# Issue order of the score matmuls for the two heads of a differential-attention pair

A Trainium2 kernel in Tile, reviewed for correctness before it was run.

## The reference

~~~python
import math
import jax, jax.numpy as jnp
from jax import lax
import numpy as np
D_MODEL = 1024
BATCH = 1
SEQ = 256
DEPTH = 1
CHUNK = 64
MEM_LEN = 256
Q_BLOCK = 128
EPS = 1e-6
RET_HEADS = 4
RET_DK = D_MODEL // RET_HEADS
RET_DV = 2 * RET_DK
RET_THETA_BASE = 10000.0
DIFF_HEADS = 8
DIFF_DK = D_MODEL // (2 * DIFF_HEADS)
DIFF_DV = 2 * DIFF_DK
ROPE_THETA = 500000.0
ROT_DIM = DIFF_DK // 4
LAMBDA_INIT_SCALE = 0.1
MEM_HEADS = 4
MEM_DH = D_MODEL // MEM_HEADS
D_FF = 2816
N_BRANCHES = 3
RET_QK_W = RET_HEADS * RET_DK
RET_V_W = RET_HEADS * RET_DV
DIFF_QK_W = DIFF_HEADS * 2 * DIFF_DK
DIFF_V_W = DIFF_HEADS * DIFF_DV
MEM_Q_W = MEM_HEADS * MEM_DH
GATE_W = N_BRANCHES * D_MODEL
IN_SPLITS = (RET_QK_W, RET_QK_W, RET_V_W, RET_V_W, DIFF_QK_W, DIFF_QK_W, DIFF_V_W, MEM_Q_W, GATE_W)
D_IN = int(sum(IN_SPLITS))
IN_OFFSETS = tuple(int(o) for o in np.cumsum(IN_SPLITS)[:-1])
kernel_name = "hybrid_retention_diffattn_memory_macaron"
def _rms(x, w=None):
    xf = x.astype(jnp.float32)
    y = xf * lax.rsqrt(jnp.mean(xf * xf, axis=-1, keepdims=True) + EPS)
    if w is not None:
        y = y * w.astype(jnp.float32)
    return y.astype(x.dtype)
def _swiglu(h, wg, wu, wd):
    return (jax.nn.silu(h @ wg) * (h @ wu)) @ wd
def _rope_partial(x, cos, sin):
    x1 = x[..., :ROT_DIM // 2]
    x2 = x[..., ROT_DIM // 2:ROT_DIM]
    return jnp.concatenate([x1 * cos - x2 * sin, x2 * cos + x1 * sin, x[..., ROT_DIM:]], axis=-1)
def _rot_interleaved(x, cos, sin):
    xe = x[..., 0::2]
    xo = x[..., 1::2]
    return jnp.stack([xe * cos - xo * sin, xo * cos + xe * sin], axis=-1).reshape(x.shape)
def _retention(q, k, v):
    B, S = q.shape[0], q.shape[1]
    N = S // CHUNK
    dt = v.dtype
    log_g = jnp.log(1.0 - 2.0 ** (-5.0 - jnp.arange(RET_HEADS, dtype=jnp.float32)))
    idx = jnp.arange(CHUNK, dtype=jnp.float32)
    d_intra = jnp.exp(log_g[:, None, None] * jnp.abs(idx[:, None] - idx[None, :])).astype(dt)
    q_dec = jnp.exp(log_g[:, None] * (idx[None, :] + 1.0)).astype(dt)
    k_dec = jnp.exp(log_g[:, None] * (CHUNK - 1.0 - idx[None, :])).astype(dt)
    c_dec = jnp.exp(log_g * CHUNK).astype(dt)
    def to_chunks(t):
        return t.reshape(B, N, CHUNK, RET_HEADS, t.shape[-1]).transpose(1, 0, 3, 2, 4)
    qc, kc, vc = to_chunks(q), to_chunks(k), to_chunks(v)
    scores = jnp.einsum('nbhcd,nbhed->nbhce', qc, kc) * d_intra
    o_intra = jnp.einsum('nbhce,nbhef->nbhcf', scores, vc)
    def step(state, xs):
        qn, kn, vn = xs
        o = jnp.einsum('bhcd,bhde->bhce', qn * q_dec[None, :, :, None], state)
        state = state * c_dec[None, :, None, None] + jnp.einsum(
            'bhcd,bhce->bhde', kn * k_dec[None, :, :, None], vn)
        return state, o
    s0 = jnp.zeros((B, RET_HEADS, RET_DK, RET_DV), dt)
    _, o_inter = lax.scan(step, s0, (qc, kc, vc))
    o = (o_intra + o_inter).transpose(1, 0, 3, 2, 4)
    return o.reshape(B, S, RET_HEADS, RET_DV)
def _diff_attention(q, k, v, lam):
    S = q.shape[1]
    scale = 1.0 / math.sqrt(DIFF_DK)
    q = q.transpose(0, 2, 3, 1, 4)
    k = k.transpose(0, 2, 3, 1, 4)
    v = v.transpose(0, 2, 1, 3)
    chunk_id = jnp.arange(S) // CHUNK
    outs = []
    for i in range(S // Q_BLOCK):
        q0, q1 = i * Q_BLOCK, (i + 1) * Q_BLOCK
        s = jnp.einsum('bhrqd,bhrkd->bhrqk', q[:, :, :, q0:q1], k[:, :, :, :q1]).astype(jnp.float32) * scale
        mask = chunk_id[q0:q1, None] >= chunk_id[None, :q1]
        p = jax.nn.softmax(jnp.where(mask, s, -jnp.inf), axis=-1)
        a = p[:, :, 0] - lam * p[:, :, 1]
        outs.append(jnp.einsum('bhqk,bhkd->bhqd', a.astype(v.dtype), v[:, :, :q1]))
    return jnp.concatenate(outs, axis=2).transpose(0, 2, 1, 3)
def _mem_attention(q, k, v):
    s = jnp.einsum('bshd,bmhd->bhsm', q, k).astype(jnp.float32) * (1.0 / math.sqrt(MEM_DH))
    p = jax.nn.softmax(s, axis=-1)
    return jnp.einsum('bhsm,bmhd->bshd', p.astype(v.dtype), v)
def setup_inputs(seed: int = 0) -> dict:
    key = jax.random.key(seed)
    ks = jax.random.split(key, 32)
    f32 = jnp.float32
    L = DEPTH
    def w(k, shape, fan_in):
        return jax.random.normal(k, shape, f32) * (fan_in ** -0.5)
    def gain(k, shape):
        return 1.0 + 0.05 * jax.random.normal(k, shape, f32)
    offset = jax.random.randint(ks[2], (BATCH, 1), 0, 64) * CHUNK
    positions = (offset + jnp.arange(SEQ)[None, :]).astype(jnp.int32)
    return {
        "x": jax.random.normal(ks[0], (BATCH, SEQ, D_MODEL), f32),
        "mem": jax.random.normal(ks[1], (BATCH, MEM_LEN, D_MODEL), f32),
        "positions": positions,
        "ffn1_norm": gain(ks[3], (L, D_MODEL)),
        "ffn1_w_gate": w(ks[4], (L, D_MODEL, D_FF), D_MODEL),
        "ffn1_w_up": w(ks[5], (L, D_MODEL, D_FF), D_MODEL),
        "ffn1_w_down": w(ks[6], (L, D_FF, D_MODEL), D_FF),
        "mix_norm": gain(ks[7], (L, D_MODEL)),
        "w_in": w(ks[8], (L, D_MODEL, D_IN), D_MODEL),
        "b_gate": 0.01 * jax.random.normal(ks[9], (L, GATE_W), f32),
        "ret_w_o": w(ks[10], (L, RET_V_W, D_MODEL), RET_V_W),
        "diff_q_norm": gain(ks[11], (L, DIFF_DK)),
        "diff_k_norm": gain(ks[12], (L, DIFF_DK)),
        "diff_lambda_q1": LAMBDA_INIT_SCALE * jax.random.normal(ks[13], (L, DIFF_DK), f32),
        "diff_lambda_k1": LAMBDA_INIT_SCALE * jax.random.normal(ks[14], (L, DIFF_DK), f32),
        "diff_lambda_q2": LAMBDA_INIT_SCALE * jax.random.normal(ks[15], (L, DIFF_DK), f32),
        "diff_lambda_k2": LAMBDA_INIT_SCALE * jax.random.normal(ks[16], (L, DIFF_DK), f32),
        "diff_subln": gain(ks[17], (L, DIFF_DV)),
        "diff_w_o": w(ks[18], (L, DIFF_V_W, D_MODEL), DIFF_V_W),
        "mem_norm": gain(ks[19], (L, D_MODEL)),
        "mem_w_kv": w(ks[20], (L, D_MODEL, 2 * MEM_Q_W), D_MODEL),
        "mem_q_norm": gain(ks[21], (L, MEM_DH)),
        "mem_k_norm": gain(ks[22], (L, MEM_DH)),
        "mem_w_o": w(ks[23], (L, MEM_Q_W, D_MODEL), MEM_Q_W),
        "w_out": w(ks[24], (L, D_MODEL, D_MODEL), D_MODEL),
        "ffn2_norm": gain(ks[25], (L, D_MODEL)),
        "ffn2_w_gate": w(ks[26], (L, D_MODEL, D_FF), D_MODEL),
        "ffn2_w_up": w(ks[27], (L, D_MODEL, D_FF), D_MODEL),
        "ffn2_w_down": w(ks[28], (L, D_FF, D_MODEL), D_FF),
        "final_norm": gain(ks[29], (L, D_MODEL)),
    }
def reference(x, mem, positions, ffn1_norm, ffn1_w_gate, ffn1_w_up, ffn1_w_down, mix_norm, w_in, b_gate,
              ret_w_o, diff_q_norm, diff_k_norm, diff_lambda_q1, diff_lambda_k1, diff_lambda_q2,
              diff_lambda_k2, diff_subln, diff_w_o, mem_norm, mem_w_kv, mem_q_norm, mem_k_norm, mem_w_o,
              w_out, ffn2_norm, ffn2_w_gate, ffn2_w_up, ffn2_w_down, final_norm):
    B, S = x.shape[0], x.shape[1]
    M = mem.shape[1]
    dt = x.dtype
    pos = positions.astype(jnp.float32)[..., None]
    ret_inv = 1.0 / (RET_THETA_BASE ** jnp.linspace(0.0, 1.0, RET_DK // 2, dtype=jnp.float32))
    ret_ang = pos * ret_inv
    r_cos = jnp.cos(ret_ang)[:, :, None, :].astype(dt)
    r_sin = jnp.sin(ret_ang)[:, :, None, :].astype(dt)
    rope_inv = 1.0 / (ROPE_THETA ** (jnp.arange(0, ROT_DIM, 2, dtype=jnp.float32) / ROT_DIM))
    d_ang = pos * rope_inv
    d_cos = jnp.cos(d_ang)[:, :, None, None, :].astype(dt)
    d_sin = jnp.sin(d_ang)[:, :, None, None, :].astype(dt)
    for l in range(DEPTH):
        x = x + 0.5 * _swiglu(_rms(x, ffn1_norm[l]), ffn1_w_gate[l], ffn1_w_up[l], ffn1_w_down[l])
        h = _rms(x, mix_norm[l])
        rq, rk, rv, rg, dq, dk, dv, mq, gates = jnp.split(h @ w_in[l], IN_OFFSETS, axis=-1)
        rq = _rot_interleaved(rq.reshape(B, S, RET_HEADS, RET_DK), r_cos, r_sin)
        rk = _rot_interleaved(rk.reshape(B, S, RET_HEADS, RET_DK), r_cos, r_sin) * (RET_DK ** -0.5)
        ro = _retention(rq, rk, rv.reshape(B, S, RET_HEADS, RET_DV))
        ro = _rms(ro).reshape(B, S, RET_V_W) * jax.nn.silu(rg)
        ret_out = ro @ ret_w_o[l]
        dq = _rope_partial(_rms(dq.reshape(B, S, DIFF_HEADS, 2, DIFF_DK), diff_q_norm[l]), d_cos, d_sin)
        dk = _rope_partial(_rms(dk.reshape(B, S, DIFF_HEADS, 2, DIFF_DK), diff_k_norm[l]), d_cos, d_sin)
        lam_init = 0.8 - 0.6 * math.exp(-0.3 * l)
        lam = (jnp.exp(jnp.sum(diff_lambda_q1[l].astype(jnp.float32) * diff_lambda_k1[l].astype(jnp.float32)))
               - jnp.exp(jnp.sum(diff_lambda_q2[l].astype(jnp.float32) * diff_lambda_k2[l].astype(jnp.float32)))
               + lam_init)
        do = _diff_attention(dq, dk, dv.reshape(B, S, DIFF_HEADS, DIFF_DV), lam)
        do = _rms(do, diff_subln[l]) * (1.0 - lam_init)
        diff_out = do.reshape(B, S, DIFF_V_W) @ diff_w_o[l]
        mk, mv = jnp.split(_rms(mem, mem_norm[l]) @ mem_w_kv[l], 2, axis=-1)
        mq = _rms(mq.reshape(B, S, MEM_HEADS, MEM_DH), mem_q_norm[l])
        mk = _rms(mk.reshape(B, M, MEM_HEADS, MEM_DH), mem_k_norm[l])
        mo = _mem_attention(mq, mk, mv.reshape(B, M, MEM_HEADS, MEM_DH))
        mem_out = mo.reshape(B, S, MEM_Q_W) @ mem_w_o[l]
        g = jax.nn.sigmoid(gates + b_gate[l]).reshape(B, S, N_BRANCHES, D_MODEL)
        merged = g[:, :, 0] * ret_out + g[:, :, 1] * diff_out + g[:, :, 2] * mem_out
        x = x + merged @ w_out[l]
        x = x + 0.5 * _swiglu(_rms(x, ffn2_norm[l]), ffn2_w_gate[l], ffn2_w_up[l], ffn2_w_down[l])
        x = _rms(x, final_norm[l])
    return x
_drawn_inputs = setup_inputs
def setup_inputs(seed=0):
    import zlib
    import numpy as np
    out = dict(_drawn_inputs(seed))
    spreads = {}
    factors = {'b_gate': 8.0,
     'diff_q_norm': 3.075,
     'diff_k_norm': 3.424,
     'diff_lambda_q1': 2.727,
     'diff_lambda_k1': 4.131,
     'diff_lambda_q2': 2.686,
     'diff_lambda_k2': 3.719,
     'diff_subln': 10.292,
     'mem_norm': 8.0,
     'mem_q_norm': 8.0,
     'mem_k_norm': 8.0,
     'ffn2_norm': 3.157}
    for name, (base, spread) in spreads.items():
        noise = np.random.default_rng([zlib.crc32(name.encode()), seed]).standard_normal(out[name].shape)
        drawn = base * np.exp(spread * noise) if base else spread * noise
        out[name] = __import__('jax').numpy.asarray(drawn.astype(out[name].dtype))
    for name, factor in factors.items():
        out[name] = (out[name] * factor).astype(out[name].dtype)
    return out
~~~

## The kernel before

This version passed the check below.

~~~python
import math
from contextlib import ExitStack, nullcontext
import numpy as np
import concourse.bass as bass
import concourse.tile as tile
from concourse import mybir
from concourse.masks import make_identity
from concourse._compat import with_exitstack
F32 = mybir.dt.float32
F32R = mybir.dt.float32r
I32 = mybir.dt.int32
AF = mybir.ActivationFunctionType
ALU = mybir.AluOpType
AX = mybir.AxisListType.X
PSUM = bass.MemoryType.PSUM
P = 128
D = 1024
S = 256
NT = S // P
KT = D // P
FF = 2816
NPAIR = FF // 256
EPS = 1e-6
RH, RDK, RDV = 4, 256, 512
DH, DDK, DDV = 8, 64, 128
MH, MDH = 4, 256
ROT = 16
CHUNK = 64
LAM_INIT = 0.8 - 0.6 * math.exp(-0.0)
O_RQ, O_RK, O_RV, O_RG = 0, 1024, 2048, 4096
O_DQ, O_DK, O_DV, O_MQ, O_G = 6144, 7168, 8192, 9216, 10240
NEG = -1e30
LEAD = S + 1 + 512
WARM = 10
MAGIC = 12582912.0
TWO_PI = 2.0 * math.pi
def _pieces():
    out, rest = [], TWO_PI
    for step in (2.0 ** -8, 2.0 ** -19, 2.0 ** -30):
        c = math.floor(rest / step) * step
        out.append(c)
        rest -= c
    out.append(rest)
    return out
C1, C2, C3, C4 = _pieces()
@with_exitstack
def layer_kernel(ctx, tc, a):
    nc = tc.nc
    V, A, G, T = nc.vector, nc.scalar, nc.gpsimd, nc.tensor
    keep = tc.keep_in_program_order
    cp = ctx.enter_context(tc.tile_pool(name="cp", bufs=1))
    gp = ctx.enter_context(tc.tile_pool(name="gp", bufs=12))
    wp = ctx.enter_context(tc.tile_pool(name="wp", bufs=3))
    tp = ctx.enter_context(tc.tile_pool(name="tp", bufs=14))
    sp = ctx.enter_context(tc.tile_pool(name="sp", bufs=24))
    pp = ctx.enter_context(tc.tile_pool(name="pp", bufs=4, space=PSUM))
    cnt = [0]
    def nm(s):
        cnt[0] += 1
        return f"{s}_{cnt[0]}"
    def big(shape, dt=F32, n="g"):
        return gp.tile([P] + shape, dt, tag="g", name=nm(n))
    def mid(shape, dt=F32, n="t"):
        return tp.tile([P] + shape, dt, tag="t", name=nm(n))
    def small(n, nme="s"):
        return sp.tile([P, n], F32, tag="s", name=nm(nme))
    def const(shape, n, dt=F32):
        return cp.tile([P] + shape, dt, tag=n, name=n)
    def psj(shape):
        return pp.tile([P] + shape, F32, tag="pj", name=nm("pj"))
    def psa(shape):
        return pp.tile([P] + shape, F32, tag="at", name=nm("at"))
    lanes = []
    def tick():
        for lane in list(lanes):
            if next(lane, None) is None:
                lanes.remove(lane)
    def start(*gens):
        def chain():
            for g in gens:
                for _ in g:
                    yield 1
        lanes.append(chain())
    def finish():
        while lanes:
            tick()
    def wchunk(w, k0, kt, n0, n, deint=False, parts=1):
        shape = [kt, n]
        raw = wp.tile([P] + shape, F32, tag="raw", name=nm("raw"))
        hi = wp.tile([P] + shape, F32R, tag="hi", name=nm("hi"))
        lo = wp.tile([P] + shape, F32R, tag="lo", name=nm("lo"))
        src = w[k0 * P:(k0 + kt) * P, n0:n0 + n].rearrange("(k p) n -> p k n", p=P)
        step = kt // parts
        for q in range(parts):
            c = slice(q * step, (q + 1) * step)
            nc.sync.dma_start(raw[:, c, :], src[:, c, :])
        for q in range(parts):
            c = slice(q * step, (q + 1) * step)
            rv, hv, lv = raw[:, c, :], hi[:, c, :], lo[:, c, :]
            hb = hv.bitcast(F32)
            if deint:
                rv = rv.rearrange("p k (i e) -> p k e i", e=2)
                hv, lv, hb = (v.rearrange("p k (e i) -> p k e i", e=2) for v in (hv, lv, hb))
            A.copy(hv, rv)
            h = step // 2
            for e in (slice(0, h), slice(h, step)):
                V.tensor_sub(lv[:, e], rv[:, e], hb[:, e])
        return hi, lo
    class Pair:
        def __init__(self, n):
            self.t = [big([KT // 2, 2, S], F32R, n) for _ in range(2)]
        def both(self, k):
            return self.t[k // 4][:, k % 4, :, :]
        def part(self, i, k0, k1):
            return self.t[k0 // 4][:, k0 % 4:(k1 - 1) % 4 + 1, i, :]
        def hi(self, k0, k1):
            return self.part(0, k0, k1)
        def lo(self, k0, k1):
            return self.part(1, k0, k1)
        def h(self, k):
            return self.t[k // 4][:, k % 4, 0, :]
        def l(self, k):
            return self.t[k // 4][:, k % 4, 1, :]
    def mm_s(ps, w, xT, ks=(0, KT), first=True, last=True, turns=True):
        hi, lo = w
        k0, k1 = ks
        def upper(nt):
            for k in range(k0, k1):
                T.matmul(ps[nt], hi[:, k, nt * P:(nt + 1) * P], xT.both(k), start=(first and k == k0), stop=False,
                         skip_group_check=True)
        def lower(nt):
            for k in range(k0, k1):
                T.matmul(ps[nt][:, 0, :], lo[:, k, nt * P:(nt + 1) * P], xT.h(k), start=False,
                         stop=(last and k == k1 - 1), skip_group_check=True)
        for f, nt in ((upper, 0), (lower, 0), (upper, 1), (lower, 1)) if turns else (
                (upper, 0), (upper, 1), (lower, 0), (lower, 1)):
            f(nt)
    def joined(ps):
        o = mid([2, S], F32, "jo")
        for nt in range(2):
            A.copy(o[:, nt, :], ps[nt][:, 1, :])
            V.tensor_add(o[:, nt, :], ps[nt][:, 0, :], o[:, nt, :])
        return o
    def mm_b(ps, w, xT, t, k0, kt, first, last, c0=0, n=512):
        hi, lo = w
        tk = slice(t * P, (t + 1) * P)
        c = slice(c0, c0 + n)
        for k in range(kt):
            T.matmul(ps, xT.h(k0 + k)[:, tk], hi[:, k, c], start=(first and k == 0), stop=False)
            T.matmul(ps, xT.l(k0 + k)[:, tk], hi[:, k, c], start=False, stop=False)
        for k in range(kt):
            T.matmul(ps, xT.h(k0 + k)[:, tk], lo[:, k, c], start=False, stop=(last and k == kt - 1))
    def mm3(o, terms):
        n = 3 * len(terms)
        i = 0
        for ah, al, bh, bl in terms:
            for l, r in ((ah, bh), (ah, bl), (al, bh)):
                T.matmul(o, l, r, start=(i == 0), stop=(i == n - 1))
                i += 1
    def proj_b(w, n0, xT):
        ps = [psj([512]) for _ in range(NT)]
        for half in range(2):
            wc = wchunk(w, half * 4, 4, n0, 512)
            for t in range(NT):
                mm_b(ps[t], wc, xT, t, half * 4, 4, half == 0, half == 1)
            if half == 0:
                tick()
        return ps
    def proj_s(w, n0, xT, deint=False, alloc=None):
        ps = [(alloc or psj)([2, S]) for _ in range(2)]
        wc = wchunk(w, 0, KT, n0, 256, deint)
        mm_s(ps, wc, xT, turns=alloc is not None)
        return joined(ps)
    st = {}
    expo = const([8], "expo")
    def pow_rstd(ms, n, out=None):
        r = small(n, "rstd") if out is None else out
        G.tensor_tensor(r, ms, expo[:, :n], ALU.pow)
        return r
    def rstd_of(ss, n, count, out=None):
        ms = small(n, "ms")
        V.tensor_scalar(ms, ss, 1.0 / count, EPS, ALU.mult, ALU.add)
        return pow_rstd(ms, n, out)
    def rows_to_free(r, alloc):
        dg = mid([NT, P], F32, "dg")
        ps = alloc([S])
        for t in range(NT):
            st["dg"] = V.tensor_scalar_mul(dg[:, t, :], ident, r[:, t:t + 1]).ins
            keep(T.matmul(ps[:, t * P:(t + 1) * P], ones, dg[:, t, :], start=True, stop=True))
        rb = mid([S], F32, "rb")
        V.tensor_copy(rb, ps)
        return rb
    def split_gain(src, col, hi, lo):
        i = A.activation(hi, src, AF.Copy, scale=col)
        return i, V.scalar_tensor_tensor(lo, src, col, hi.bitcast(F32), ALU.mult, ALU.subtract)
    NCOL = a["cols"].shape[1]
    vcol = const([NCOL], "vcol")
    A.preload_act_table(AF.Silu)
    G_MQ, G_MK, G_SUB, G_DQ, G_MIX, G_MEM, G_F2 = 0, 2, 4, 5, 7, 15, 23
    def col(i):
        return vcol[:, i:i + 1]
    ident = const([P], "ident")
    ones = const([P], "ones")
    def transpose(out, in_):
        T.transpose(out, in_, ident)
    lead = [big([2, LEAD], F32, "lead") for _ in range(KT // 2)]
    lsrc = a["lead"].rearrange("p (k c) -> p k c", c=LEAD)
    cut = S + 1 + 256
    nc.sync.dma_start(lead[0][:, 0, 0:cut], lsrc[:, 0, 0:cut])
    nc.sync.dma_start(lead[0].rearrange("p k c -> p (k c)")[:, cut:], a["lead"][:, cut:2 * LEAD])
    for k in (2, 3):
        nc.sync.dma_start(lead[1][:, k - 2, :], lsrc[:, k, :])
    for q in (2, 3):
        nc.sync.dma_start(lead[q], lsrc[:, 2 * q:2 * q + 2, :])
    V.memset(ones, 1.0)
    V.memset(expo, -0.5)
    warm = psa([P])
    for i in range(WARM):
        T.matmul(warm, ones, ones, start=True, stop=True)
    make_identity(nc, ident)
    def split_rows(xr, g0):
        p = Pair("xp")
        for k in range(KT):
            split_gain(xr[:, k, :], col(g0 + k), p.h(k), p.l(k))
        return p
    class Hidden:
        def __init__(self, hi, lo):
            self.hi, self.lo = hi, lo
        def h(self, k):
            return self.hi[:, k, :]
        def l(self, k):
            return self.lo[:, k, :]
    def ffn(xT, w, rb, hooks, first, alloc, end=None):
        wg, wu, wd = w
        acc = []
        state = {}
        def hidden(sg, av):
            rv = state["rb"].unsqueeze(1).broadcast_to([P, 2, S])
            V.tensor_mul(sg, sg, rv)
            A.activation(sg, sg, AF.Silu)
            V.tensor_mul(av, av, sg)
            ah = mid([2, S], F32R, "ah")
            al = mid([2, S], F32R, "al")
            A.copy(ah, av)
            V.tensor_sub(al, av, ah.bitcast(F32))
            return Hidden(ah, al)
        def gate_up(j, alloc=None):
            return proj_s(wg, j * 256, xT, alloc=alloc), proj_s(wu, j * 256, xT, alloc=alloc)
        raw = [first, gate_up(1, alloc)]
        state["rb"] = rb()
        ready = [hidden(*p) for p in raw]
        for j in range(NPAIR):
            aT = ready.pop(0)
            if j in hooks:
                hooks[j]()
            if j == 0:
                with tc.issue_after(st["dg"]):
                    ready.append(hidden(*gate_up(j + 2)))
            elif j + 2 < NPAIR:
                ready.append(hidden(*gate_up(j + 2)))
            wc = wchunk(wd, 2 * j, 2, 0, D)
            if j == 0:
                acc = [[psa([512]) for _ in range(2)] for _ in range(NT)]
            if end and j == NPAIR - 2:
                held = wc, aT
                continue
            if end and j == NPAIR - 1:
                for t, c0, n in end:
                    ps = acc[t][c0 // 512][:, 0:n] if c0 % 512 == 0 else psj([n])
                    fresh = c0 % 512 != 0
                    mm_b(ps, *held, t, 0, 2, fresh, False, c0, n)
                    mm_b(ps, wc, aT, t, 0, 2, False, True, c0, n)
                acc.append(ps)
                continue
            for t in range(NT):
                for hf in range(2):
                    mm_b(acc[t][hf], wc, aT, t, 0, 2, j == 0, j == NPAIR - 1, hf * 512)
        return acc
    def resid(x, acc, t, hf, scale=0.5):
        c = slice(hf * 512, (hf + 1) * 512)
        return V.scalar_tensor_tensor(x[:, t, c], acc[t][hf], scale, x[:, t, c], ALU.mult, ALU.add)
    rows = const([288], "rows")
    gqk = const([2], "gqk")
    nlam = const([1], "nlam")
    cosT = const([2, S], "cosT")
    sinT = const([2, S], "sinT")
    dtab = const([NT, 2, 2, ROT], "dtab")
    rinv = const([1], "rinv")
    dinv = const([8], "dinv")
    dgain = rows[:, 0:32].rearrange("p (i d) -> p i d", d=ROT)
    lamr = rows[:, 32:288].rearrange("p (i d) -> p i d", d=DDK)
    def vcols():
        keep(G.dma_start(vcol, a["cols"]))
        keep(V.tensor_scalar_mul(col(G_SUB), col(G_SUB), 1.0 - LAM_INIT))
        keep(V.memset(vcol[0:ROT, G_DQ:G_DQ + 2], 1.0))
        keep(V.memset(vcol[64:64 + ROT, G_DQ:G_DQ + 2], 1.0))
        keep(V.tensor_mul(gqk, vcol[:, G_MQ:G_MQ + 2], vcol[:, G_MK:G_MK + 2]))
    def sincos(ang, n, cos_out, sin_out):
        n0 = mid([n], F32, "n0")
        n1 = mid([n], F32, "n1")
        n2 = mid([n], F32, "n2")
        def turns():
            V.tensor_scalar(n0, ang, 1.0 / TWO_PI, MAGIC, ALU.mult, ALU.add)
            V.tensor_scalar_sub(n0, n0, MAGIC)
        def take(*terms):
            for m, c in terms:
                V.scalar_tensor_tensor(ang, m, -c, ang, ALU.mult, ALU.add)
        turns()
        V.tensor_scalar_add(n2, n0, MAGIC * 2.0 ** 20)
        V.tensor_scalar_sub(n2, n2, MAGIC * 2.0 ** 20)
        V.tensor_sub(n0, n0, n2)
        V.tensor_scalar_add(n1, n0, MAGIC * 2.0 ** 12)
        V.tensor_scalar_sub(n1, n1, MAGIC * 2.0 ** 12)
        take((n2, C1), (n2, C2), (n1, C1), (n1, C2), (n2, C3))
        turns()
        take((n0, C1), (n0, C2), (n1, C3), (n2, C4), (n0, C3), (n1, C4), (n0, C4))
        turns()
        take((n0, C1), (n0, C2), (n0, C3 + C4))
        lim = 3.1415925
        V.tensor_scalar(ang, ang, lim, -lim, ALU.min, ALU.max)
        A.activation(sin_out, ang, AF.Sin)
        V.tensor_scalar_mul(n0, ang, -1.0)
        V.tensor_max(ang, ang, n0)
        V.tensor_scalar(ang, ang, -1.0, math.pi / 2, ALU.mult, ALU.add)
        A.activation(cos_out, ang, AF.Sin)
    def tables_ret():
        pi = mid([S], I32, "pi")
        keep(G.dma_start(pi, a["positions"].partition_broadcast(P)))
        keep(G.dma_start(rinv, a["c_rinv"]))
        keep(G.dma_start(dinv, a["c_dinv"].partition_broadcast(P)))
        keep(G.dma_start(rows[:, 0:288], a["rows"].partition_broadcast(P)))
        ang = mid([S], F32, "ang")
        V.tensor_copy(ang, pi)
        V.tensor_scalar_mul(ang, ang, rinv)
        sincos(ang, S, cosT[:, 0, :], sinT[:, 0, :])
        V.tensor_copy(cosT[:, 1, :], cosT[:, 0, :])
        V.tensor_scalar_mul(sinT[:, 1, :], sinT[:, 0, :], -1.0)
    def tables_diff():
        pc = small(2, "pc")
        pci = const([2], "pci", I32)
        keep(G.dma_start(pci, a["positions"].rearrange("(t p) -> p t", p=P)))
        V.tensor_copy(pc, pci)
        ang2 = small(16, "ang2")
        for t in range(NT):
            V.tensor_scalar_mul(ang2[:, t * 8:(t + 1) * 8], dinv, pc[:, t:t + 1])
        cs = small(16, "cs")
        sn = small(16, "sn")
        sincos(ang2, 16, cs, sn)
        for t in range(NT):
            for i in range(2):
                c8 = cs[:, t * 8:(t + 1) * 8]
                s8 = sn[:, t * 8:(t + 1) * 8]
                V.tensor_mul(dtab[:, t, i, 0, 0:8], c8, dgain[:, i, 0:8])
                V.tensor_mul(dtab[:, t, i, 0, 8:16], c8, dgain[:, i, 8:16])
                V.scalar_tensor_tensor(dtab[:, t, i, 1, 0:8], s8, -1.0, dgain[:, i, 8:16], ALU.mult, ALU.mult)
                V.tensor_mul(dtab[:, t, i, 1, 8:16], s8, dgain[:, i, 0:8])
    def lam():
        pr = mid([2, DDK], F32, "pr")
        V.tensor_mul(pr, lamr[:, 0:4:2, :], lamr[:, 1:4:2, :])
        sm = small(2, "sm")
        V.reduce_sum(sm, pr, axis=AX)
        A.activation(sm, sm, AF.Exp)
        V.tensor_sub(nlam, sm[:, 1:2], sm[:, 0:1])
        V.tensor_scalar_add(nlam, nlam, -LAM_INIT)
    x = big([NT, D], F32, "x")
    def first_ffn1():
        pg, pu = ([psa([2, S]) for _ in range(2)] for _ in range(2))
        xT = Pair("xp")
        w = [[wp.tile([P, KT // 2, 512], F32R, tag=n, name=nm(n)) for n in ("hi", "lo")] for _ in range(2)]
        def split_w(k, c):
            hi, lo = (v[:, k % 4, c] for v in w[k // 4])
            raw = lead[k // 2][:, k % 2, S + 1:][:, c]
            keep(A.copy(hi, raw))
            keep(V.tensor_sub(lo, raw, hi.bitcast(F32)))
        def mm(ps, k, c0):
            hi, lo = (v[:, k % 4, c0:c0 + 256] for v in w[k // 4])
            for nt in range(2):
                T.matmul(ps[nt], hi[:, nt * P:(nt + 1) * P], xT.both(k), start=(k == 0), stop=False,
                         skip_group_check=True)
            for nt in range(2):
                T.matmul(ps[nt][:, 0, :], lo[:, nt * P:(nt + 1) * P], xT.h(k), start=False, stop=(k == KT - 1),
                         skip_group_check=True)
        for k in range(KT):
            blk = lead[k // 2][:, k % 2, :]
            for i in split_gain(blk[:, 0:S], blk[:, S:S + 1], xT.h(k), xT.l(k)):
                keep(i)
            for c in ((slice(0, 256), slice(256, 512)) if k == 0 else (slice(0, 512),)):
                split_w(k, c)
            mm(pg, k, 0)
            mm(pu, k, 256)
        st["xT"] = xT
        return joined(pg), joined(pu)
    def stats1():
        xv = a["x"].rearrange("(t p) d -> p t d", p=P)
        for t in range(NT):
            nc.sync.dma_start(x[:, t, :], xv[:, t, :])
        return token_rstd(psa, "half1")
    def token_rstd(alloc, name, behind=None):
        ss = small(NT, "ss")
        j = big([NT, D], F32, "sq")
        with tc.issue_after(behind) if behind else nullcontext():
            for t in range(NT):
                A.activation(j[:, t, :], x[:, t, :], AF.Square, accum_out=ss[:, t:t + 1])
        r = rstd_of(ss, NT, D)
        rb = rows_to_free(r, alloc)
        st[name] = const([NT], name)
        V.tensor_scalar_mul(st[name], r, 0.5)
        return rb
    def mem_load():
        mt = big([KT, S], F32, "memT")
        nc.sync.dma_start(mt, a["memT"].rearrange("(k p) t -> p k t", p=P))
        m = big([NT, D], F32, "mem")
        nc.sync.dma_start(m, a["mem"].rearrange("(t p) d -> p t d", p=P))
        st["mem"], st["mt"] = m, mt
    def mem_norm():
        m = st["mem"]
        ss = small(NT, "ss")
        for t in range(NT):
            A.activation(m[:, t, :], m[:, t, :], AF.Square, accum_out=ss[:, t:t + 1])
        memr = const([NT], "memr")
        rstd_of(ss, NT, D, out=memr)
        memr2 = const([NT], "memr2")
        V.tensor_mul(memr2, memr, memr)
        st["memr"], st["memr2"] = memr, memr2
        st["memT"] = split_rows(st["mt"], G_MEM)
    hooks = {1: vcols, 2: tables_ret, 3: tables_diff, 5: mem_load, 7: mem_norm}
    w1s = (a["ffn1_w_gate"], a["ffn1_w_up"], a["ffn1_w_down"])
    pgu = first_ffn1()
    acc = ffn(st["xT"], w1s, stats1, hooks, pgu, psj)
    hT = Pair("hp")
    def mix_norm():
        xs = big([NT, D], F32, "xs")
        for t in range(NT):
            for hf in range(2):
                resid(x, acc, t, hf, st["half1"][:, t:t + 1])
            ss = small(1, "ss")
            A.activation(xs[:, t, :], x[:, t, :], AF.Square, accum_out=ss)
            r = rstd_of(ss, 1, D)
            V.tensor_scalar_mul(xs[:, t, :], x[:, t, :], r)
        lam()
        yield 1
        yield 1
        for q in range(4):
            ps = psa([2, S])
            for k in range(2):
                for t in range(NT):
                    transpose(ps[:, k, t * P:(t + 1) * P], xs[:, t, (2 * q + k) * P:(2 * q + k + 1) * P])
            for k in range(2):
                kk = 2 * q + k
                split_gain(ps[:, k, :], col(G_MIX + kk), hT.h(kk), hT.l(kk))
            if q == 1:
                yield 1
    start(mix_norm())
    tick()
    memT = st["memT"]
    w_in = a["w_in"]
    w_kv = a["mem_w_kv"]
    def group_stats(ps, ss, n, width):
        for i in range(n):
            j = mid([width], F32, "junk")
            A.activation(j, ps[:, i * width:(i + 1) * width], AF.Square, accum_out=ss[:, i:i + 1])
    mk = big([NT, D], F32, "mk")
    mkh = big([MH, 2, S], F32R, "mkh")
    mkl = big([MH, 2, S], F32R, "mkl")
    def mem_kT():
        yield 1
        yield 1
        for h in range(MH):
            ps = psa([2, S])
            for d in range(2):
                for t in range(NT):
                    transpose(ps[:, d, t * P:(t + 1) * P], mk[:, t, h * MDH + d * P:h * MDH + (d + 1) * P])
            for d in range(2):
                split_gain(ps[:, d, :], gqk[:, d:d + 1], mkh[:, h, d, :], mkl[:, h, d, :])
            yield 1
    for b in range(2):
        ps = proj_b(w_kv, b * 512, memT)
        for t in range(NT):
            ss = small(2, "ss")
            group_stats(ps[t], ss, 2, MDH)
            V.tensor_scalar_mul(ss, ss, st["memr2"][:, t:t + 1])
            r = rstd_of(ss, 2, MDH)
            V.tensor_scalar_mul(r, r, st["memr"][:, t:t + 1])
            for i in range(2):
                c = slice(b * 512 + i * MDH, b * 512 + (i + 1) * MDH)
                V.tensor_scalar_mul(mk[:, t, c], ps[t][:, i * MDH:(i + 1) * MDH], r[:, i:i + 1])
        tick()
    start(mem_kT())
    mvh = big([NT, D], F32R, "mvh")
    mvl = big([NT, D], F32R, "mvl")
    for b in range(2):
        ps = proj_b(w_kv, D + b * 512, memT)
        for t in range(NT):
            c = slice(b * 512, (b + 1) * 512)
            split_gain(ps[t], st["memr"][:, t:t + 1], mvh[:, t, c], mvl[:, t, c])
        tick()
    def diff_nat(off, which):
        nat = big([NT, D], F32, "dn")
        for b in range(2):
            ps = proj_b(w_in, off + b * 512, hT)
            for t in range(NT):
                sq = mid([512], F32, "sq")
                A.activation(sq, ps[t], AF.Square)
                ss = small(8, "ss")
                V.reduce_sum(ss, sq.rearrange("p (g d) -> p g d", d=DDK), axis=AX)
                r = rstd_of(ss, 8, DDK)
                V.tensor_mul(
                    nat[:, t, b * 512:(b + 1) * 512].rearrange("p (g d) -> p g d", d=DDK),
                    ps[t].rearrange("p (g d) -> p g d", d=DDK),
                    r.unsqueeze(2).broadcast_to([P, 8, DDK]),
                )
            tick()
        return nat
    def diff_T(nat, which, oT):
        for t in range(NT):
            v = nat[:, t, :].rearrange("p (g d) -> p g d", d=DDK)
            t1 = mid([16, ROT], F32, "r1")
            t2 = mid([16, ROT], F32, "r2")
            ca = dtab[:, t, which, 0, :].unsqueeze(1).broadcast_to([P, 16, ROT])
            sa = dtab[:, t, which, 1, 0:8].unsqueeze(1).broadcast_to([P, 16, 8])
            sb = dtab[:, t, which, 1, 8:16].unsqueeze(1).broadcast_to([P, 16, 8])
            V.tensor_mul(t1, v[:, :, 0:ROT], ca)
            V.tensor_mul(t2[:, :, 0:8], v[:, :, 8:16], sa)
            V.tensor_mul(t2[:, :, 8:16], v[:, :, 0:8], sb)
            V.tensor_add(v[:, :, 0:ROT], t1, t2)
        yield 1
        yield 1
        for h2 in range(DH // 2):
            ps = psa([2, S])
            for i in range(2):
                for t in range(NT):
                    transpose(ps[:, i, t * P:(t + 1) * P], nat[:, t, (2 * h2 + i) * P:(2 * h2 + i + 1) * P])
            V.tensor_scalar_mul(oT[:, 2 * h2:2 * h2 + 2, :], ps, col(G_DQ + which))
            if h2 == 1:
                yield 1
    dqn = diff_nat(O_DQ, 0)
    dqT = big([DH, S], F32, "dqT")
    start(diff_T(dqn, 0, dqT))
    dkn = diff_nat(O_DK, 1)
    dkT = big([DH, S], F32, "dkT")
    start(diff_T(dkn, 1, dkT))
    mqn = {}
    mss = const([NT * MH], "mss")
    mrq = const([NT * MH], "mrq")
    for b in range(2):
        ps = proj_b(w_in, O_MQ + b * 512, hT)
        for t in range(NT):
            group_stats(ps[t], mss[:, t * MH + 2 * b:t * MH + 2 * b + 2], 2, MDH)
            mqn[b, t] = mid([512], F32, "mq")
            V.tensor_copy(mqn[b, t], ps[t])
        tick()
    mo = Pair("mo")
    def mem_head(h):
        ps = psa([2, S])
        for d in range(2):
            for t in range(NT):
                c = (h % 2) * MDH + d * P
                transpose(ps[:, d, t * P:(t + 1) * P], mqn[h // 2, t][:, c:c + P])
        qh = mid([2, S], F32R, "qh")
        ql = mid([2, S], F32R, "ql")
        A.copy(qh, ps)
        V.tensor_sub(ql, ps, qh.bitcast(F32))
        yield 1
        ps = psa([NT, S])
        for t in range(NT):
            c = slice(t * P, (t + 1) * P)
            mm3(ps[:, t, :], [(qh[:, d, c], ql[:, d, c], mkh[:, h, d, :], mkl[:, h, d, :]) for d in range(2)])
        mx = small(2, "mx")
        V.reduce_max(mx, ps, axis=AX)
        nb = small(2, "nb")
        sums = small(2, "sums")
        e = mid([NT, S], F32, "e")
        for t in range(NT):
            sc = mrq[:, t * MH + h:t * MH + h + 1]
            V.scalar_tensor_tensor(nb[:, t:t + 1], mx[:, t:t + 1], -1.0, sc, ALU.mult, ALU.mult)
            A.activation(e[:, t, :], ps[:, t, :], AF.Exp, bias=nb[:, t:t + 1], scale=sc,
                         accum_out=sums[:, t:t + 1])
        rs = small(2, "rs")
        V.reciprocal(rs, sums)
        for t in range(NT):
            V.tensor_scalar_mul(e[:, t, :], e[:, t, :], rs[:, t:t + 1])
        yield 1
        pt = psa([2, S])
        for m in range(2):
            for t in range(NT):
                transpose(pt[:, m, t * P:(t + 1) * P], e[:, t, m * P:(m + 1) * P])
        eh = mid([2, S], F32R, "eh")
        el = mid([2, S], F32R, "el")
        A.copy(eh, pt)
        V.tensor_sub(el, pt, eh.bitcast(F32))
        yield 1
        po = psa([2, S])
        for d in range(2):
            c = slice(h * MDH + d * P, h * MDH + (d + 1) * P)
            mm3(po[:, d, :], [(mvh[:, m, c], mvl[:, m, c], eh[:, m, :], el[:, m, :]) for m in range(2)])
        hs = mo.hi(2 * h, 2 * h + 2)
        A.copy(hs, po)
        V.tensor_sub(mo.lo(2 * h, 2 * h + 2), po, hs.bitcast(F32))
    rstd_of(mss, NT * MH, MDH, out=mrq)
    V.tensor_scalar_mul(mrq, mrq, 1.0 / math.sqrt(MDH))
    def wait(n):
        for _ in range(n):
            yield 1
    for h in range(MH):
        start(wait(h), mem_head(h))
    dv = big([NT, D], F32, "dv")
    for b in range(2):
        ps = proj_b(w_in, O_DV + b * 512, hT)
        for t in range(NT):
            A.copy(dv[:, t, b * 512:(b + 1) * 512], ps[t])
        tick()
    do = Pair("do")
    def diff_pair(hp):
        heads = (2 * hp, 2 * hp + 1)
        sums = small(8, "sums")
        es = []
        s2 = [[psa([3, P]) for _ in range(2)] for _ in heads]
        def score(i, r, t):
            pr, h = slice(r * 64, (r + 1) * 64), heads[i]
            keep(T.matmul(s2[i][r][:, t:2 * t + 1, :], dqT[pr, h, t * P:(t + 1) * P], dkT[pr, h, 0:(t + 1) * P],
                          start=True, stop=True))
        score(0, 1, 0)
        with tc.high_priority():
            score(0, 0, 0)
            for i, t in ((1, 0), (0, 1), (1, 1)):
                for r in (1, 0):
                    score(i, r, t)
        for i, h in enumerate(heads):
            e, s = [], s2[i]
            mx = small(6, "mx")
            for r in range(2):
                V.memset(s[r][0:64, 0:3:2, 64:128], NEG)
                V.reduce_max(mx[:, 3 * r:3 * r + 3], s[r], axis=AX)
            V.tensor_max(mx[:, 1:6:3], mx[:, 1:6:3], mx[:, 2:6:3])
            V.tensor_scalar_mul(mx, mx, -0.125)
            for r in range(2):
                w = mid([3, P], F32, "e")
                A.activation(w[:, 0, :], s[r][:, 0, :], AF.Exp, bias=mx[:, 3 * r:3 * r + 1], scale=0.125,
                             accum_out=sums[:, 2 * i + r:2 * i + r + 1])
                A.activation(w[:, 1:3, :], s[r][:, 1:3, :], AF.Exp, bias=mx[:, 3 * r + 1:3 * r + 2], scale=0.125,
                             accum_out=sums[:, 4 + 2 * i + r:5 + 2 * i + r])
                e.append(w)
            es.append(e)
        yield 1
        yield 1
        rs = small(8, "rs")
        V.reciprocal(rs, sums)
        cf = small(4, "cf")
        V.tensor_mul(cf, rs[:, 1:8:2], sums[:, 0:8:2])
        V.tensor_scalar_mul(cf, cf, nlam)
        for i in range(2):
            e, w = es[i]
            V.scalar_tensor_tensor(e[:, 0, :], w[:, 0, :], cf[:, i:i + 1], e[:, 0, :], ALU.mult, ALU.add)
            V.scalar_tensor_tensor(e[:, 1:3, :], w[:, 1:3, :], cf[:, 2 + i:3 + i], e[:, 1:3, :],
                                   ALU.mult, ALU.add)
        yield 1
        yield 1
        aT = []
        for i in range(2):
            e = es[i][0]
            pt = psa([3, P])
            for c in range(3):
                transpose(pt[:, c, :], e[:, c, :])
            at = mid([3, P], F32, "aT")
            A.copy(at, pt)
            aT.append(at)
        yield 1
        po = psa([2, 2, P])
        for i, h in enumerate(heads):
            c = slice(h * DDV, (h + 1) * DDV)
            T.matmul(po[:, 0, i, :], aT[i][:, 0, :], dv[:, 0, c], start=True, stop=True)
            T.matmul(po[:, 1, i, :], aT[i][:, 1, :], dv[:, 0, c], start=True, stop=False)
            T.matmul(po[:, 1, i, :], aT[i][:, 2, :], dv[:, 1, c], start=False, stop=True)
        pf = po.rearrange("p t i d -> p (t i) d")
        sq = mid([4, P], F32, "sq")
        A.activation(sq, pf, AF.Square)
        ss = small(4, "ss")
        V.reduce_sum(ss, sq, axis=AX)
        r0 = rs[:, 0:8:2]
        V.tensor_mul(ss, ss, r0)
        V.tensor_mul(ss, ss, r0)
        r = rstd_of(ss, 4, DDV)
        V.tensor_mul(r, r, r0)
        dn = mid([4, P], F32, "dn")
        V.tensor_mul(dn, pf, r.unsqueeze(2).broadcast_to([P, 4, P]))
        yield 1
        yield 1
        pt = psa([2, S])
        for i in range(2):
            for t in range(NT):
                transpose(pt[:, i, t * P:(t + 1) * P], dn[:, t * 2 + i, :])
        split_gain(pt, col(G_SUB), do.hi(2 * hp, 2 * hp + 2), do.lo(2 * hp, 2 * hp + 2))
    def gates(b):
        g = big([NT, D], F32, "tg")
        for n in range(2):
            c = slice(n * 512, (n + 1) * 512)
            bias = mid([512], F32, "bg")
            G.dma_start(bias, a["b_gate"][b * D + n * 512:b * D + (n + 1) * 512].partition_broadcast(P))
            ps = proj_b(w_in, O_G + b * D + n * 512, hT)
            for t in range(NT):
                V.tensor_add(g[:, t, c], ps[t], bias)
                A.activation(g[:, t, c], g[:, t, c], AF.Tanh, scale=0.5)
            tick()
        return g
    def merge(g, n, ps, m):
        c = slice(n * 512, (n + 1) * 512)
        for t in range(NT):
            gs = g[:, t, c]
            V.scalar_tensor_tensor(gs, gs, 1.0, ps[t], ALU.add, ALU.mult)
            if m is not None:
                V.tensor_add(m[:, t, c], m[:, t, c], gs)
    def branch(g, w, oT, m):
        for n in range(2):
            merge(g, n, proj_b(w, n * 512, oT), m)
            tick()
    start(wait(0), diff_pair(0), diff_pair(2))
    start(wait(5), diff_pair(1), diff_pair(3))
    m = gates(2)
    branch(m, a["mem_w_o"], mo, None)
    ro = [Pair("ro") for _ in range(2)]
    def ret_rope(o):
        t2 = mid([2, S], F32, "rt")
        V.tensor_mul(t2, o, sinT)
        V.tensor_mul(o, o, cosT)
        V.tensor_add(o[:, 0, :], o[:, 0, :], t2[:, 1, :])
        V.tensor_add(o[:, 1, :], o[:, 1, :], t2[:, 0, :])
        return o
    def ret_proj(h):
        dm = mid([3, P], F32, "dm")
        nc.sync.dma_start(dm, a["c_decay"][h].rearrange("p (c q) -> p c q", q=P))
        qT = ret_rope(proj_s(w_in, O_RQ + h * RDK, hT, True))
        tick()
        kT = ret_rope(proj_s(w_in, O_RK + h * RDK, hT, True))
        tick()
        pv = proj_b(w_in, O_RV + h * RDV, hT)
        rv = big([2, NT, RDV], F32R, "rv")
        for t in range(NT):
            A.copy(rv[:, 0, t, :], pv[t])
            V.tensor_sub(rv[:, 1, t, :], pv[t], rv[:, 0, t, :].bitcast(F32))
        tick()
        pg = proj_b(w_in, O_RG + h * RDV, hT)
        sg = []
        for t in range(NT):
            s = mid([RDV], F32, "sg")
            A.activation(s, pg[t], AF.Tanh, scale=0.5)
            V.scalar_tensor_tensor(s, s, 1.0, pg[t], ALU.add, ALU.mult)
            sg.append(s)
        tick()
        start(ret_attn(h, qT, kT, rv, sg, dm))
    def ret_attn(h, qT, kT, rv, sg, dm):
        ps = psa([3, P])
        pf = ps.rearrange("p c q -> p (c q)")
        for e in range(2):
            T.matmul(pf[:, 0:S], kT[:, e, 0:P], qT[:, e, :], start=(e == 0), stop=(e == 1))
        for e in range(2):
            T.matmul(ps[:, 2, :], kT[:, e, P:2 * P], qT[:, e, P:2 * P], start=(e == 0), stop=(e == 1))
        V.tensor_mul(dm, ps, dm)
        sh = mid([3, P], F32R, "sh")
        sl = mid([3, P], F32R, "sl")
        A.copy(sh, dm)
        V.tensor_sub(sl, dm, sh.bitcast(F32))
        yield 1
        ss = small(2, "ss")
        yield 1
        po = []
        for t in range(NT):
            p = psa([RDV])
            terms = ((0, 0),) if t == 0 else ((1, 0), (2, 1))
            mm3(p, [(sh[:, c, :], sl[:, c, :], rv[:, 0, k, :], rv[:, 1, k, :]) for c, k in terms])
            j = mid([RDV], F32, "junk")
            A.activation(j, p, AF.Square, accum_out=ss[:, t:t + 1])
            po.append(p)
        r = rstd_of(ss, 2, RDV)
        V.tensor_scalar_mul(r, r, 0.5)
        for t in range(NT):
            V.scalar_tensor_tensor(sg[t], po[t], r[:, t:t + 1], sg[t], ALU.mult, ALU.mult)
        yield 1
        yield 1
        o = ro[h // 2]
        f0 = (h % 2) * 4
        for t in range(NT):
            pt = psa([4, P])
            for f in range(4):
                transpose(pt[:, f, :], sg[t][:, f * P:(f + 1) * P])
            tk = slice(t * P, (t + 1) * P)
            hs = o.hi(f0, f0 + 4)[:, :, tk]
            A.copy(hs, pt)
            V.tensor_sub(o.lo(f0, f0 + 4)[:, :, tk], pt, hs.bitcast(F32))
    ret_proj(0)
    ret_proj(1)
    t1 = gates(1)
    branch(t1, a["diff_w_o"], do, m)
    ret_proj(2)
    ret_proj(3)
    t0 = gates(0)
    finish()
    mp = Pair("mp")
    def merged_T(n):
        for q in (2 * n, 2 * n + 1):
            ps = psj([2, S])
            for k in range(2):
                for t in range(NT):
                    transpose(ps[:, k, t * P:(t + 1) * P], m[:, t, (2 * q + k) * P:(2 * q + k + 1) * P])
            hs = mp.hi(2 * q, 2 * q + 2)
            A.copy(hs, ps)
            V.tensor_sub(mp.lo(2 * q, 2 * q + 2), ps, hs.bitcast(F32))
    for n in range(2):
        ps = [psj([512]) for _ in range(NT)]
        for q in range(4):
            wc = wchunk(a["ret_w_o"], q * 4, 4, n * 512, 512)
            for t in range(NT):
                mm_b(ps[t], wc, ro[q // 2], t, (q % 2) * 4, 4, q == 0, q == 3)
            if n == 1 and q == 1:
                merged_T(0)
        merge(t0, n, ps, m)
    acc = [[psa([512]) for _ in range(2)] for _ in range(NT)]
    xT = Pair("fp")
    def out_T(q):
        ps = psa([2, S])
        for k in range(2):
            for t in range(NT):
                transpose(ps[:, k, t * P:(t + 1) * P], x[:, t, (2 * q + k) * P:(2 * q + k + 1) * P])
        for k in range(2):
            kk = 2 * q + k
            st["fp"] = split_gain(ps[:, k, :], col(G_F2 + kk), xT.h(kk), xT.l(kk))[0].ins
    for half in range(2):
        for hf in range(2):
            wc = wchunk(a["w_out"], half * 4, 4, hf * 512, 512)
            for t in range(NT):
                mm_b(acc[t][hf], wc, mp, t, half * 4, 4, half == 0, half == 1)
                if half == 1 and hf == 1 and t == 0:
                    out_T(0)
                    out_T(1)
            if half == 0 and hf == 0:
                merged_T(1)
            if half == 1:
                for t in range(NT):
                    resid(x, acc, t, hf)
    def first_ffn2():
        pg, pu = ([psj([2, S]) for _ in range(2)] for _ in range(2))
        w0 = wchunk(a["ffn2_w_gate"], 0, KT, 0, 256, parts=2)
        w1 = wchunk(a["ffn2_w_up"], 0, KT, 0, 256, parts=2)
        mm_s(pg, w0, xT, (0, 4), last=False)
        mm_s(pu, w1, xT, (0, 4), last=False)
        out_T(2)
        out_T(3)
        mm_s(pg, w0, xT, (4, 8), first=False)
        jg = joined(pg)
        mm_s(pu, w1, xT, (4, 8), first=False)
        return jg, joined(pu)
    pgu = first_ffn2()
    gfin = big([D], F32, "gfin")
    G.dma_start(gfin, a["final_norm"].partition_broadcast(P))
    w2s = (a["ffn2_w_gate"], a["ffn2_w_up"], a["ffn2_w_down"])
    end = ((0, 0, 512), (0, 512, 512), (1, 0, 512), (1, 512, 256), (1, 768, 256))
    acc = ffn(xT, w2s, lambda: token_rstd(psj, "half2", st["fp"]), {}, pgu, psa, end)
    ov = a["out"].rearrange("(t p) d -> p t d", p=P)
    o = big([NT, D], F32, "o")
    def scaled(t, c0, c1, r):
        if t == 0 or c1 <= 512:
            keep(A.activation(o[:, t, c0:c1], o[:, t, c0:c1], AF.Copy, scale=r))
        else:
            keep(V.scalar_tensor_tensor(o[:, t, c0:c1], x[:, t, c0:c1], r, gfin[:, c0:c1], ALU.mult, ALU.mult))
    def added(ps, t, c0, c1):
        keep(V.scalar_tensor_tensor(x[:, t, c0:c1], ps, st["half2"][:, t:t + 1], x[:, t, c0:c1], ALU.mult, ALU.add))
    def squared(t, c0, c1, ss):
        keep(A.activation(mid([c1 - c0], F32, "junk"), x[:, t, c0:c1], AF.Square, accum_out=ss))
    def mean(ms, ss, fresh):
        if fresh:
            keep(V.tensor_scalar(ms, ss, 1.0 / D, EPS, ALU.mult, ALU.add))
        else:
            keep(V.scalar_tensor_tensor(ms, ss, 1.0 / D, ms, ALU.mult, ALU.add))
    def gained(t, c0, c1):
        keep(V.tensor_mul(o[:, t, c0:c1], x[:, t, c0:c1], gfin[:, c0:c1]))
    def block_first():
        ss, ms = small(2, "ss"), small(1, "ms")
        for hf in range(2):
            c0, c1 = hf * 512, hf * 512 + 512
            added(acc[0][hf], 0, c0, c1)
            squared(0, c0, c1, ss[:, hf:hf + 1])
            gained(0, c0, c1)
            mean(ms, ss[:, hf:hf + 1], hf == 0)
        r = pow_rstd(ms, 1)
        for c0, c1 in ((0, 512), (512, D)):
            scaled(0, c0, c1, r)
            nc.sync.dma_start(ov[:, 0, c0:c1], o[:, 0, c0:c1])
    def block_last():
        ss, ms = small(3, "ss"), small(1, "ms")
        added(acc[1][0], 1, 0, 512)
        squared(1, 0, 512, ss[:, 0:1])
        gained(1, 0, 512)
        added(acc[1][1], 1, 512, D)
        squared(1, 512, 768, ss[:, 1:2])
        mean(ms, ss[:, 0:1], True)
        added(acc[2], 1, 768, D)
        keep(V.scalar_tensor_tensor(mid([256], F32, "junk"), x[:, 1, 768:D], 1.0, x[:, 1, 768:D], ALU.mult, ALU.mult,
                                    accum_out=ss[:, 2:3]))
        mean(ms, ss[:, 1:2], False)
        mean(ms, ss[:, 2:3], False)
        r = pow_rstd(ms, 1)
        cuts = ((256, 512), (512, 768), (0, 256), (768, D))
        for c0, c1 in cuts:
            scaled(1, c0, c1, r)
        for eng, c0, c1 in ((nc.sync, 256, 768), (nc.scalar, 0, 256), (nc.sync, 768, D)):
            eng.dma_start(ov[:, 1, c0:c1], o[:, 1, c0:c1])
    block_first()
    block_last()
def _constants():
    f = np.float32
    lin = np.arange(RDK // 2, dtype=f) * (f(1) / f(RDK // 2 - 1))
    rinv = f(1) / np.power(10000.0, lin.astype(np.float64)).astype(f)
    dinv = f(1) / np.power(500000.0, np.arange(0, ROT, 2) / ROT).astype(f)
    i = np.arange(S)
    dec = np.zeros((RH, P, 3 * P), f)
    for h in range(RH):
        lg = np.float64(np.log(1.0 - 2.0 ** (-5.0 - h)).astype(f))
        full = np.exp(lg * np.abs(i[:, None] - i[None, :]))
        full = full * ((i[:, None] // CHUNK) <= (i[None, :] // CHUNK)) * RDK ** -0.5
        dec[h, :, 0:S] = full[0:P, :]
        dec[h, :, S:] = full[P:, P:]
    return {
        "c_rinv": rinv.reshape(P, 1).astype(f),
        "c_dinv": dinv.astype(f),
        "c_decay": dec,
    }
def _arrays(inputs):
    v = {n: np.ascontiguousarray(x)[0] for n, x in inputs.items()}
    def cols(n):
        return v[n].reshape(-1, P).T
    def twice(n):
        return np.concatenate([v[n], v[n]]).reshape(P, 1)
    out = {n: v[n] for n in v if v[n].ndim == 2}
    out["positions"] = v["positions"]
    out["final_norm"] = v["final_norm"]
    out["b_gate"] = v["b_gate"]
    lead = np.concatenate(
        [v["x"].T, v["ffn1_norm"].reshape(D, 1), v["ffn1_w_gate"][:, 0:256], v["ffn1_w_up"][:, 0:256]], axis=1)
    out["lead"] = lead.reshape(KT, P, LEAD).transpose(1, 0, 2).reshape(P, KT * LEAD)
    out["memT"] = v["mem"].T
    out["cols"] = np.concatenate(
        [cols("mem_q_norm"), cols("mem_k_norm"), cols("diff_subln"), twice("diff_q_norm"),
         twice("diff_k_norm"), cols("mix_norm"), cols("mem_norm"), cols("ffn2_norm")], axis=1)
    out["rows"] = np.concatenate(
        [v["diff_q_norm"][:ROT], v["diff_k_norm"][:ROT], v["diff_lambda_q1"], v["diff_lambda_k1"],
         v["diff_lambda_q2"], v["diff_lambda_k2"]])
    out.update(_constants())
    return {n: np.ascontiguousarray(x) for n, x in out.items()}
def kernel(**inputs):
    import concourse.bacc as bacc
    from concourse.bass_utils import run_bass_kernel_spmd
    nc = bacc.Bacc("TRN2", target_bir_lowering=False, num_devices=1)
    arrays, args = {}, {}
    for name, v in _arrays(inputs).items():
        arrays[f"in_{name}"] = v
        args[name] = nc.dram_tensor(f"in_{name}", v.shape, mybir.dt.from_np(v.dtype), kind="ExternalInput").ap()
    args["out"] = nc.dram_tensor("out_0", (S, D), F32, kind="ExternalOutput").ap()
    with tile.TileContext(nc) as tc:
        layer_kernel(tc, args)
    r = run_bass_kernel_spmd(nc, [arrays], core_ids=[0])
    return r.results[0]["out_0"].reshape(1, S, D)
~~~

## The change

In `diff_pair`, the eight score matmuls of a head pair fill four PSUM tiles, one for each head and softmax branch, and alternate between the two 64-row halves of the PE array. The new order opens the pair with the second head's first query block, then issues both query blocks of the first head back to back, and ends with the second head's remaining block. The first matmul stays at normal priority and the other seven follow at high priority in a fixed order. The softmax work still takes the first head first, and the values computed do not change.

~~~diff
--- before.py
+++ after.py
@@ -618,12 +618,12 @@
         def score(i, r, t):
             pr, h = slice(r * 64, (r + 1) * 64), heads[i]
             keep(T.matmul(s2[i][r][:, t:2 * t + 1, :], dqT[pr, h, t * P:(t + 1) * P], dkT[pr, h, 0:(t + 1) * P],
                           start=True, stop=True))
-        score(0, 1, 0)
+        score(1, 1, 0)
         with tc.high_priority():
-            score(0, 0, 0)
-            for i, t in ((1, 0), (0, 1), (1, 1)):
+            score(1, 0, 0)
+            for i, t in ((0, 0), (0, 1), (1, 1)):
                 for r in (1, 0):
                     score(i, r, t)
         for i, h in enumerate(heads):
             e, s = [], s2[i]
~~~

## The check

The check is the build for the chip, then a run in the instruction-level simulator with its race detector on. The run must end, and the outputs must be finite and agree with the reference within bounds. The ways it can end:

A. it passes
B. a data race: two accesses to the same memory (SBUF, PSUM or DRAM) that nothing orders, a PSUM bank conflict among them
C. a semaphore race: a wait that different increments can meet, or an increment or clear that is not ordered with a wait and can change what the wait sees
D. deadlock or hang: instructions wait on each other for ever, whether the build finds the cycle, the simulator stops, or the run times out
E. NaN or inf turns up in an output or on the way
F. wrong values: finite, but they differ from the reference by more than the check allows
G. a read of memory that was never written or still holds another tile's data, or an access out of bounds
H. the build refuses the kernel: no space, an operand or instruction that the hardware rules do not allow, or a check of the builder such as low-precision accumulation
I. the chip stops the program with an error

## The review, before the run

**Coverage.** The old sequence of `(i, r, t)` is 010, 000, 110, 100, then 011, 001, 111, 101, reading `(0,1,0)` as 010. The new sequence is 110, 100, 010, 000, then 011, 001, 111, 101. All eight triples appear exactly once in both. `s2[i][r][:, t:2 * t + 1, :]` gives block 0 for t=0 and blocks 1 and 2 for t=1, so every column of `[3, P]` is written before `reduce_max` reads it. No read of unwritten PSUM arises.

**PSUM slots.** Tag `at` has 4 slots and `s2` needs all four at once, in both orders. The first-write order changes from s2[0][1], s2[0][0], s2[1][1], s2[1][0] to s2[1][1], s2[1][0], s2[0][1], s2[0][0].
- A slot is bound at first write, so the `psa` call order does not matter. The old code already wrote s2[0][1] before s2[0][0].
- Between the first and fourth first-writes, no other `at` tile is opened in program order, because the generator does not yield there.
- No lane holds an `at` tile across a `yield`. `mem_head`, `diff_T`, `ret_attn` and `diff_pair` all finish with each PSUM tile before yielding.
- Zero live tiles plus four is exactly four, so program order is feasible and the scheduler cannot be cornered. Head 0's softmax needed all four slots before the change as well, because its t=1 scores come fifth and sixth.

**Kept order and priority.** `keep` chains the score matmuls in the order the code lists them. That order agrees with the first-write order of the tag, so the two constraints form no cycle. The opening matmul is at normal priority. The other seven sit in `tc.high_priority()` behind it through the chain, as before.

**Row-group concurrency.** This place deserves the least trust. r=1 uses partitions 64 to 127 and r=0 uses 0 to 63, so neighbouring matmuls can overlap in the array. The Trainium skill's PSUM page says two row tiles must not write one bank at the same time.
- The bank sequence is now 11, 10, 01, 00, 01, 00, 11, 10.
- Each neighbouring pair differs in `r` and therefore in bank. The new junction `score(0,0,0)` then `score(0,1,1)` goes from s2[0][0] to s2[0][1], which are separate tiles.
- The same bank recurs at distance two for head 0, but with the same `r`. Those are successive matmuls on the same rows, into disjoint columns.
- A `[3, P]` fp32 tile is 1536 bytes and is padded to a full bank, so no two tiles share one.

**Accumulation bits.** Each score matmul is its own group with `start=True, stop=True`. The second start in a bank clears bits, not the block 0 data, and nothing accumulates there afterwards. The old code did this too.

**PE against ACT and DVE.** `V.memset(s[r][0:64, 0:3:2, 64:128], NEG)`, `reduce_max` and the `Exp` activations depend on both t=0 and t=1 writes of the same tile, and Tile tracks that. While head 0 is read, the remaining writes go to head 1's banks. Reuse of a bank by a later tile waits for its last reader.

**Semaphores.** There are no hand-written increments or waits. The column counts are still four matmuls of 128 followed by four of 256, so the completion pattern on PE is unchanged.

**Other tags.** The `t` tiles for `w`, the `s` tiles and the `g` tiles are allocated and first written in the same order, because `for i, h in enumerate(heads)` is unchanged. Their slot counts are unaffected.

**Inputs and numerics.** `dqT` and `dkT` are indexed by `heads[i]`, `pr` and `t` inside `score`, and the output tile uses the same `i` and `r`. Head 1's scores therefore still land in s2[1]. Operand values and per-element arithmetic are identical, and the mask, maxima and sums follow the tile index rather than the issue order.

Chances: A 94%, B 2%, C 0.5%, D 2%, E 0.3%, F 0.5%, G 0.2%, H 0.4%, I 0.1%.

Forecast: A

## The result

The version passed the check.

## An earlier try

An earlier version of this change failed with a data race:

~~~text
PsumBankConflict: PSUM bank conflict (core 0): PE WRITE(at_490_3091) and the earlier PE WRITE(at_490_3091) both use PSUM bank 3, partitions 0-31, and nothing orders them: the earlier instruction is PE instruction #1750 and engine PE is only synchronized with PE instructions through #1732. PSUM collision: two Tensor Engine matmuls from different row tiles (stationary operands at SBUF partitions 0 and 64, tiling mode 64x128) write the same PSUM bank quadrant (partitions 0-127 and 0-127) without ordering. The PE array runs different row tiles of one tiling mode concurrently; on trn2 this is NRT error 1004 (PSUM_COLLISION) at 4 or more fp32 columns per matmul and silently wrong sums at 1-2 columns. Order the two with a semaphore wait, or put them on different banks. (neuron-cc's scheduler fences such pairs, in a pass concourse does not run; Tile serializes the accesses to each PSUM bank.)
[cut]
~~~

From that version to this one:

~~~diff
--- before.py
+++ after.py
@@ -614,39 +614,31 @@
         heads = (2 * hp, 2 * hp + 1)
         sums = small(8, "sums")
         es = []
-        bank = [psa([4, P]) for _ in range(3)]
-        at0 = {(0, 1): (0, 0), (1, 1): (0, 1), (0, 0): (1, 0), (1, 0): (1, 1)}
-        at1 = {(0, 1): (0, 2), (0, 0): (2, 0), (1, 0): (1, 2), (1, 1): (2, 2)}
+        s2 = [[psa([3, P]) for _ in range(2)] for _ in heads]
         def score(i, r, t):
             pr, h = slice(r * 64, (r + 1) * 64), heads[i]
-            b, c = (at0, at1)[t][i, r]
-            keep(T.matmul(bank[b][:, c:c + t + 1, :], dqT[pr, h, t * P:(t + 1) * P], dkT[pr, h, 0:(t + 1) * P],
-                          start=True, stop=True, skip_group_check=True))
-        order = [(i, r, 0) for i in range(2) for r in (1, 0)] + [(0, 1, 1), (0, 0, 1), (1, 0, 1), (1, 1, 1)]
-        score(*order[0])
+            keep(T.matmul(s2[i][r][:, t:2 * t + 1, :], dqT[pr, h, t * P:(t + 1) * P], dkT[pr, h, 0:(t + 1) * P],
+                          start=True, stop=True))
+        score(1, 1, 0)
         with tc.high_priority():
-            for c in order[1:]:
-                score(*c)
-        mx = small(12, "mx")
-        for b in range(3):
-            s = bank[b]
-            if b < 2:
-                V.memset(s[0:64, 0:2, 64:128], NEG)
-                V.memset(s[0:64, 3, 64:128], NEG)
-            else:
-                V.memset(s[0:64, 1:4:2, 64:128], NEG)
-            V.reduce_max(mx[:, 4 * b:4 * b + 4], s, axis=AX)
-        V.tensor_max(mx[:, 2:8:4], mx[:, 2:8:4], mx[:, 3:8:4])
-        V.tensor_max(mx[:, 8:12:2], mx[:, 8:12:2], mx[:, 9:12:2])
-        V.tensor_scalar_mul(mx, mx, -0.125)
-        for i in range(2):
-            e = []
+            score(1, 0, 0)
+            for i, t in ((0, 0), (0, 1), (1, 1)):
+                for r in (1, 0):
+                    score(i, r, t)
+        for i, h in enumerate(heads):
+            e, s = [], s2[i]
+            mx = small(6, "mx")
+            for r in range(2):
+                V.memset(s[r][0:64, 0:3:2, 64:128], NEG)
+                V.reduce_max(mx[:, 3 * r:3 * r + 3], s[r], axis=AX)
+            V.tensor_max(mx[:, 1:6:3], mx[:, 1:6:3], mx[:, 2:6:3])
+            V.tensor_scalar_mul(mx, mx, -0.125)
             for r in range(2):
                 w = mid([3, P], F32, "e")
-                for (b, c), d0, d1, k in ((at0[i, r], 0, 1, 0), (at1[i, r], 1, 3, 4)):
-                    j = 4 * b + c
-                    A.activation(w[:, d0:d1, :], bank[b][:, c:c + d1 - d0, :], AF.Exp, bias=mx[:, j:j + 1], scale=0.125,
-                                 accum_out=sums[:, k + 2 * i + r:k + 2 * i + r + 1])
+                A.activation(w[:, 0, :], s[r][:, 0, :], AF.Exp, bias=mx[:, 3 * r:3 * r + 1], scale=0.125,
+                             accum_out=sums[:, 2 * i + r:2 * i + r + 1])
+                A.activation(w[:, 1:3, :], s[r][:, 1:3, :], AF.Exp, bias=mx[:, 3 * r + 1:3 * r + 2], scale=0.125,
+                             accum_out=sums[:, 4 + 2 * i + r:5 + 2 * i + r])
                 e.append(w)
             es.append(e)
         yield 1
~~~

## Why

**Row tiles and banks.** This is the riskiest place, and the earlier try shows it. In `score`, `pr, h = slice(r * 64, (r + 1) * 64), heads[i]` puts the operands on partitions 0 to 63 or 64 to 127, so r=0 and r=1 are different row tiles. The line `s2 = [[psa([3, P]) for _ in range(2)] for _ in heads]` gives each (head, r) its own tile, and a `[3, P]` fp32 tile of 1536 bytes is padded to a whole bank. Among the pair's scores each bank therefore takes one row tile. In i, r notation the new bank order is 11, 10, 01, 00, 01, 00, 11, 10. Neighbours always differ in bank, and each repeat of a bank comes from the same rows.

**What the earlier try did differently.** It packed the scores into three `[4, P]` tiles. By `at0`, `bank[0]` held only r=1 and `bank[1]` only r=0 for the first query block. By `at1`, those two kept that rule, but `(0, 0): (2, 0)` and `(1, 1): (2, 2)` put r=0 and r=1 together in `bank[2]`. Its order ended `(0, 0, 1), (1, 0, 1), (1, 1, 1)`, so one matmul into `bank[1]` stood between the two, and no wait.

The tool reported two PE writes to one tile, with "stationary operands at SBUF partitions 0 and 64". Among the three tiles, only `bank[2]` fits that. It also said that PE was synchronized with PE only through an earlier instruction, so program order did not order the pair. The columns were disjoint, which did not help, because the conflict is counted by bank and quadrant.

**Reuse of a bank by a new tile.** A slot that last held a tile from the other row half could raise the same conflict. A new tile takes the slot only after the last readers of the old one, and those readers waited for the PE writes. The new write is therefore ordered behind the old through DVE or ACT.

**Slots.** Tag `at` has `bufs=4`, and the pair needs all four. The four first writes are the first four scores, in the order the code lists them, and `keep` holds that order on PE. No other `at` tile is opened between them, since the generator does not yield there. Other lanes finish with their `at` tiles before they yield. A fifth tile first written after these four would have to wait until the softmax work of one of the heads had freed a slot.

**Coverage and routing.** The eight triples are the same set as before, and each head's two blocks fill columns 0 to 2 of its tile. `score` picks the tile, the head and the rows from the same `i` and `r`, so the order cannot send a score to the wrong tile. A dropped triple would leave columns unwritten for `reduce_max` to read (not run).

**Accumulation bits.** Every score has `start=True, stop=True`. The second start in a bank clears bits and not data, by the Trainium skill's PSUM page, and block 0 is already complete.

**Not settled.** The earlier try also changed the memsets, maxima and activations, so the two versions are not a one-line pair. The tool text ties the failure to the mixed bank. Nothing shows whether the new order is faster, or how the scheduler placed other work between the scores.

## On a chip

The pass leaves open how the neighbouring 64-row matmuls overlap on the array and whether their separate banks stay free of a collision error in a run on a chip; no chip run is shown. That different row tiles writing one bank and quadrant at once raise the error on trn2 at these widths rests on the Trainium skill's PSUM page, and that the banks here are separate rests on the code.

## The review in hindsight

The forecast was right. The deciding step was to write out the banks, "11, 10, 01, 00, 01, 00, 11, 10", and to check the repeats as well as the neighbours: "The same bank recurs at distance two for head 0, but with the same `r`." It spelled out the repeats for head 0 alone; head 1's banks recur at distance six, also with the same `r`. That is the test the earlier try fails, since its third bank took r=0 and then r=1 with one matmul between. The review also named row-group concurrency as the place deserving the least trust, which is where the earlier try broke.

One step was left thin. The review says "Reuse of a bank by a later tile waits for its last reader" but files it under PE against ACT and DVE. It did not add that this same wait is what orders two PE writes from different row tiles across tiles, where the chain of scores says nothing. The conclusion is unaffected.

The slot count was carried through with the right question, whether any lane keeps an `at` tile across a `yield`, and it rests on lines that can be read.

## What to carry to other kernels

When small-K matmuls use different partition halves, list for each PSUM bank which row tiles write it, and check the repeats of a bank as well as the neighbouring instructions. Program order on the tensor engine does not keep two row tiles of one tiling mode from writing at the same time, and disjoint columns do not keep them apart; give each row tile its own bank or put a wait or an explicit drain between them. A reordering that keeps one row tile per bank does not raise this question among those matmuls, though the reuse of the bank by a later tile still has to be checked, while a packing that saves a bank by mixing row tiles of one tiling mode in the same bank and quadrant needs an explicit ordering.
